# A change to a kernel

A Trainium2 kernel in Tile. Each change is traced through the code before it is run; then its result is given, and at the end why.

## The inputs

From the reference program:

~~~python
D_MODEL = 1024
BATCH = 1
SEQ = 1024
DEPTH = 1
GLA_HEADS = 4
GLA_DK = 64
GLA_DV = 128
GLA_KEY = GLA_HEADS * GLA_DK
GLA_VAL = GLA_HEADS * GLA_DV
GLA_RANK = 16
GLA_TAU = 16.0
GLA_CHUNK = 64
SGU_HEADS = 4
SGU_CHUNK = 128
SGU_W = 512
SGU_DH = SGU_W // SGU_HEADS
CONV_GROUPS = 4
CONV_W = 512
CONV_K = 3
N_BRANCH = 3
D_FF = 2816
FFN_CONV_K = 3
EPS = 1e-6
IN_SPLITS = (GLA_KEY, GLA_KEY, GLA_VAL, GLA_VAL, GLA_RANK, SGU_W, SGU_W, CONV_W, CONV_W, CONV_W, N_BRANCH * D_MODEL)
IN_COLS = 2 * GLA_KEY + 2 * GLA_VAL + GLA_RANK + 2 * SGU_W + 3 * CONV_W + N_BRANCH * D_MODEL
kernel_name = 'hybrid_gla_sgu_shortconv_convffn'
_first_inputs = setup_inputs
_narrow_inputs = setup_inputs
~~~

The reference program's inputs, by name, type and shape:

~~~text
x: float32 [1, 1024, 1024]
norm_mix: float32 [1, 1024]
w_in: float32 [1, 1024, 7184]
gla_w_alpha: float32 [1, 16, 256]
gla_b_alpha: float32 [1, 256]
gla_norm: float32 [1, 512]
gla_w_out: float32 [1, 512, 1024]
sgu_ln_g: float32 [1, 512]
sgu_ln_b: float32 [1, 512]
sgu_ws: float32 [1, 4, 128, 128]
sgu_bs: float32 [1, 4, 128]
sgu_w_out: float32 [1, 512, 1024]
conv_w: float32 [1, 3, 512]
conv_w_out: float32 [1, 512, 1024]
w_o: float32 [1, 1024, 1024]
norm_ffn: float32 [1, 1024]
ffn_w_up: float32 [1, 1024, 5632]
ffn_conv_w: float32 [1, 3, 5632]
ffn_conv_b: float32 [1, 5632]
ffn_w_down: float32 [1, 2816, 1024]
norm_final: float32 [1024]
~~~

## The kernel

This version passes the check below.

~~~python
from contextlib import ExitStack
import numpy as np
import concourse.bass as bass
import concourse.tile as tile
from concourse import mybir
from concourse._compat import with_exitstack
from concourse.masks import make_identity
F32 = mybir.dt.float32
F32R = mybir.dt.float32r
I32 = mybir.dt.int32
AF = mybir.ActivationFunctionType
ALU = mybir.AluOpType
P = 128
T = 1024
D = 1024
NK = D // P
NT = T // P
HALF = 512
D_FF = 2816
NF = D_FF // P
EPS = 1e-6
GROUPS = (6, 6, 6, 4)
C_Q, C_K, C_V, C_GO, C_AL, C_SU, C_SV, C_CB, C_CC, C_CX, C_GT = (
    0, 256, 512, 1024, 1536, 1552, 2064, 2576, 3088, 3600, 4112)
V_NM, V_NF, V_BA, V_GN, V_CW, V_FW, V_FB, V_N = 0, 8, 16, 18, 22, 34, 166, 210
def plan():
    names = ["wv0", "wv1", "wv2", "wv3"]
    names += ["cc0", "cx0", "cb0", "q0", "k0", "cc1", "cx1", "cb1", "q1", "k1",
              "cc2", "cx2", "cb2", "cc3", "cx3", "cb3"]
    def merge(b):
        r = []
        for dt in range(NK):
            r.append(f"gt{b}{dt}")
            if dt % 2 == 0:
                r.append(f"y{b}{dt}")
        return r
    names += merge(2) + [f"go{h}" for h in range(4)] + merge(0)
    names += ["sv0", "sv1", "sv2", "sv3"] + [f"su{h}" for h in range(4)] + merge(1)
    names += [f"wo{dt}" for dt in range(NK)]
    f0 = 0
    ups = []
    for gi, g in enumerate(GROUPS):
        ups.append([(f"fg{f}", f"fu{f}") for f in range(f0, f0 + g)])
        f0 += g
    for gi, g in enumerate(GROUPS):
        for f, pair in enumerate(ups[gi]):
            if gi == 0 or f > 0:
                names += list(pair)
        if gi + 1 < len(GROUPS):
            names += list(ups[gi + 1][0])
            names += [f"dn{gi}{dt}" for dt in range(NK)]
        else:
            names += [f"dr{f}" for f in range(f0 - g, f0)]
    return names
def width(name):
    if name.startswith("wv"):
        return 2 * 528
    if name.startswith("dn"):
        return GROUPS[int(name[2])] * P
    return 1024
def host_layout(inp):
    w_in = inp["w_in"][0]
    w_up = inp["ffn_w_up"][0]
    w_dn = inp["ffn_w_down"][0]
    outs = (inp["gla_w_out"][0], inp["sgu_w_out"][0], inp["conv_w_out"][0])
    cols = {"q": C_Q, "k": C_K, "go": C_GO, "su": C_SU, "cb": C_CB, "cc": C_CC, "cx": C_CX}
    def kt(w):
        n, c = w.shape
        return w.reshape(n // P, P, c).transpose(1, 0, 2).reshape(-1)
    starts = np.cumsum((0,) + GROUPS)
    parts = []
    for name in plan():
        if name[:2] == "wv":
            r = slice(256 * int(name[2]), 256 * int(name[2]) + 256)
            parts.append(kt(np.concatenate([w_in[r, C_AL:C_AL + 16], w_in[r, C_V:C_V + 512]], axis=1)))
        elif name[:2] == "sv":
            r = slice(256 * int(name[2]), 256 * int(name[2]) + 256)
            parts.append(kt(w_in[r, C_SV:C_SV + 512]))
        elif name[:2] == "gt":
            c = C_GT + int(name[2]) * D + int(name[3]) * P
            parts.append(kt(w_in[:, c:c + P]))
        elif name[:2] == "wo":
            c = int(name[2]) * P
            parts.append(kt(inp["w_o"][0][:, c:c + P]))
        elif name[:2] in ("fg", "fu"):
            c = int(name[2:]) * P + (D_FF if name[1] == "u" else 0)
            parts.append(kt(w_up[:, c:c + P]))
        elif name[:2] == "dn":
            g, c = int(name[2]), int(name[3]) * P
            parts.append(kt(w_dn[starts[g] * P:starts[g + 1] * P, c:c + P]))
        elif name[:2] == "dr":
            f = int(name[2:])
            parts.append(w_dn[f * P:f * P + P].reshape(-1))
        elif name[0] == "y":
            w = outs[int(name[1])]
            c = int(name[2]) * P
            parts.append(np.stack([w[:, c:c + P], w[:, c + P:c + 2 * P]])
                         .reshape(2, 4, P, P).transpose(2, 0, 1, 3).reshape(-1))
        else:
            h = int(name[-1])
            c = cols[name[:-1]] + h * P
            parts.append(kt(w_in[:, c:c + P]))
    wst = np.concatenate(parts)
    def pv(v):
        return v.reshape(-1, P).T
    fw, cw = inp["ffn_conv_w"][0], inp["conv_w"][0]
    vec = np.concatenate(
        [pv(inp["norm_mix"][0]), pv(inp["norm_ffn"][0]), pv(inp["gla_b_alpha"][0]), pv(inp["gla_norm"][0])]
        + [pv(cw[i]) for i in range(3)] + [pv(fw[i]) for i in range(3)] + [pv(inp["ffn_conv_b"][0])], axis=1)
    xt = inp["x"][0].reshape(NT, P, NK, P).transpose(0, 3, 2, 1)
    wst_t = inp["sgu_ws"][0].transpose(2, 0, 1)
    rows = np.concatenate([inp["sgu_ln_g"][0], inp["sgu_ln_b"][0], inp["sgu_bs"][0].reshape(-1), inp["norm_final"]])
    arr = {"wst": wst, "vec": vec, "xt": xt, "x": inp["x"][0], "ws": wst_t, "wal": inp["gla_w_alpha"][0], "rows": rows}
    return {k: np.ascontiguousarray(v) for k, v in arr.items()}
@with_exitstack
def trunk_kernel(ctx: ExitStack, tc: tile.TileContext, wst, vec, xt, x, ws, wal, rows, out):
    nc = tc.nc
    const = ctx.enter_context(tc.tile_pool(name="const", bufs=1))
    sm = ctx.enter_context(tc.tile_pool(name="sm", bufs=2))
    hpool = ctx.enter_context(tc.tile_pool(name="hpool", bufs=1))
    wpool = ctx.enter_context(tc.tile_pool(name="wpool", bufs=3))
    bpool = ctx.enter_context(tc.tile_pool(name="bpool", bufs=25))
    big = ctx.enter_context(tc.tile_pool(name="big", bufs=3, space=bass.MemoryType.PSUM))
    sml = ctx.enter_context(tc.tile_pool(name="sml", bufs=2, space=bass.MemoryType.PSUM))
    ctx.enter_context(tc.manual_schedule(engines={mybir.EngineType.SP}))
    def B(shape=(P, T), dt=F32, name="b"):
        return bpool.tile(list(shape), dt, name=name, tag="b")
    def PS():
        return big.tile([P, T], F32, name="ps", tag="ps")
    def PSS():
        return sml.tile([P, HALF], F32, name="pss", tag="pss")
    def f(ap):
        return ap.bitcast(F32)
    def mm(o, l, r, start, stop):
        nc.tensor.matmul(o, lhsT=l, rhs=r, start=start, stop=stop)
    names = plan()
    offs = {}
    o = 0
    for n in names:
        offs[n] = o
        o += P * width(n)
    shapes = {}
    ready = {}
    pos = [0]
    def prep_next():
        if pos[0] >= len(names):
            return
        n = names[pos[0]]
        pos[0] += 1
        w = width(n)
        raw = B((P, w), name="wbr") if n[:2] == "wv" else wpool.tile([P, w], F32, name="raw", tag="raw", bufs=2)
        nc.sync.dma_start(out=raw, in_=wst[offs[n]:offs[n] + P * w].rearrange("(p n) -> p n", p=P))
        if n[:2] in ("wv", "sv", "dr"):
            hi, lo = B((P, w), F32R, "wbh"), B((P, w), F32R, "wbl")
        else:
            hi = wpool.tile([P, w], F32R, name="whi", tag="whi")
            lo = wpool.tile([P, w], F32R, name="wlo", tag="wlo")
        nc.scalar.copy(hi, raw)
        eng = nc.vector if n in ("wv0", "wv2") else nc.gpsimd
        eng.tensor_tensor(lo, raw, f(hi), op=ALU.subtract)
        ready[n] = (hi, lo)
    def weights(n, ahead=2):
        i = names.index(n)
        while pos[0] < min(len(names), i + 1 + ahead):
            prep_next()
        return ready.pop(n)
    def kview(w, c=P):
        return tuple(t.rearrange("p (k c) -> p k c", c=c) for t in w)
    def dense(ps, w, mh, ml, halves=(0, 1), k0=0):
        hi, lo = w
        n = hi.shape[1]
        for k in range(n):
            for hf in halves:
                s = slice(hf * HALF, hf * HALF + HALF)
                mm(ps[:, s], hi[:, k], mh(k0 + k)[:, s], k == 0, False)
                mm(ps[:, s], hi[:, k], ml(k0 + k)[:, s], False, False)
                mm(ps[:, s], lo[:, k], mh(k0 + k)[:, s], False, k == n - 1)
    def split(t, eng=None):
        hi, lo = B(dt=F32R, name="hi"), B(dt=F32R, name="lo")
        nc.scalar.copy(hi, t)
        (eng or nc.vector).tensor_tensor(lo, t, f(hi), op=ALU.subtract)
        return hi, lo
    vecs = const.tile([P, V_N], F32, name="vecs")
    nc.sync.dma_start(out=vecs, in_=vec)
    eps = const.tile([P, 1], F32, name="eps")
    nc.vector.memset(eps, EPS)
    warm = const.tile([P, 1], F32, name="warm")
    nc.scalar.activation(warm, eps, AF.Sqrt)
    xps, xrows = [], []
    def load_x(c):
        xp = wpool.tile([P, NK, P], F32, name="xp", tag="wlo" if c % 2 else "whi")
        if c == 0:
            nc.sync.dma_start(out=xp[:, 0:4], in_=xt[c, :, 0:4])
            nc.sync.dma_start(out=xp[:, 4:8], in_=xt[c, :, 4:8])
        else:
            nc.sync.dma_start(out=xp, in_=xt[c])
        xps.append(xp)
    def load_rows(c):
        xr = B(name="xr")
        nc.sync.dma_start(out=xr, in_=x[c * P:c * P + P])
        xrows.append(xr)
    load_x(0)
    ident = const.tile([P, P], F32, name="ident")
    make_identity(nc, ident)
    ones = const.tile([P, P], F32, name="ones")
    nc.vector.memset(ones, 1.0)
    walpha = const.tile([16, 256], F32, name="walpha")
    mask = const.tile([P, P], F32, name="mask")
    nc.gpsimd.memset(mask, 1.0)
    nc.gpsimd.affine_select(mask, mask, pattern=[[1, P]], compare_op=ALU.is_ge, fill=0.0, base=0,
                            channel_multiplier=-1)
    nc.gpsimd.memset(mask[0:64, 64:128], 0.0)
    dec = const.tile([P, 2, 16], F32, name="dec")
    def col(i):
        return vecs[:, i:i + 1]
    h_hi = hpool.tile([P, NK, T], F32R, name="h_hi")
    h_lo = hpool.tile([P, NK, T], F32R, name="h_lo")
    rst = const.tile([P, NT], F32, name="rst")
    xhl = {}
    def scale_piece(c):
        xp = xps[c]
        eng = nc.vector if c < 2 else nc.gpsimd
        hi, lo = B((P, NK, P), F32R, "xgh"), B((P, NK, P), F32R, "xgl")
        parts = (slice(0, 4), slice(4, 8)) if c == 0 else (slice(0, 8),)
        for ks in parts:
            n = ks.stop - ks.start
            g = vecs[:, V_NM + ks.start:V_NM + ks.stop].unsqueeze(2).broadcast_to([P, n, P])
            eng.tensor_tensor(xp[:, ks], xp[:, ks], g, op=ALU.mult)
            nc.scalar.copy(hi[:, ks], xp[:, ks])
        for ks in parts:
            nc.vector.tensor_tensor(lo[:, ks], xp[:, ks], f(hi)[:, ks], op=ALU.subtract)
        xhl[c] = (xp, hi, lo)
    def rstd_of(rs, ps, n):
        nc.scalar.activation(rs, ps, AF.Sqrt, scale=1.0 / n, bias=eps)
        nc.vector.reciprocal(rs, rs)
    def spread(ps, j, r):
        mm(ps[:, j * P:j * P + P], r.broadcast_to([P, P]), ident, True, True)
    def rstd_piece(c):
        rs = rst[:, c:c + 1]
        nc.scalar.activation(xrows[c], xrows[c], AF.Square, accum_out=rs)
        rstd_of(rs, rs, D)
    spreads = {}
    def spread_piece(c):
        spreads[c] = PSS()
        spread(spreads[c], 0, rst[:, c:c + 1])
    def norm_piece(c):
        xg = xhl[c][0]
        cs = slice(c * P, c * P + P)
        ps = spreads.pop(c)
        nc.vector.tensor_tensor(xg, xg, ps[:, :P].unsqueeze(1).broadcast_to([P, NK, P]), op=ALU.mult)
        nc.scalar.copy(h_hi[:, :, cs], xg)
        nc.vector.tensor_tensor(h_lo[:, :, cs], xg, f(h_hi)[:, :, cs], op=ALU.subtract)
    def hh(k):
        return h_hi[:, k]
    def hl(k):
        return h_lo[:, k]
    vas = [B((P, 2, 528), name="va") for _ in range(4)]
    ET = mybir.EngineType
    ps = PSS()
    for _ in range(20):
        mm(ps[:, :P], ones, ones, True, True)
    with tc.manual_schedule(engines={ET.PE, ET.Activation, ET.DVE, ET.Pool}):
        scale_piece(0)
        wv = [kview(weights(f"wv{i}", 0), 528) for i in range(4)]
        load_rows(0)
        for c in (1, 2):
            load_x(c)
            load_rows(c)
        nc.sync.dma_start(out=walpha, in_=wal)
        scale_piece(1)
        rstd_piece(0)
        for c in range(NT):
            if c + 3 < NT:
                load_x(c + 3)
                load_rows(c + 3)
            _, xh, xl = xhl[c]
            ps = PS()
            for i, (q, part) in enumerate(((0, 0), (1, 0), (0, 1), (2, 0), (1, 1), (3, 0), (2, 1), (3, 1))):
                w = wv[q][part]
                for k in (2 * q, 2 * q + 1):
                    for o0, i0, n in ((0, 0, 272), (HALF, 272, 256)):
                        r = w[:, k % 2, i0:i0 + n]
                        mm(ps[:, o0:o0 + n], xh[:, k], r, i == 0 and k == 0, i == 7 and k == 7)
                        if part == 0:
                            mm(ps[:, o0:o0 + n], xl[:, k], r, False, False)
            spread_piece(c)
            if c + 2 < NT:
                scale_piece(c + 2)
            if c + 1 < NT:
                rstd_piece(c + 1)
            va = vas[c // 2]
            rs = rst[:, c:c + 1]
            nc.scalar.activation(va[:, c % 2, 0:272], ps[:, 0:272], AF.Copy, scale=rs)
            nc.scalar.activation(va[:, c % 2, 272:528], ps[:, HALF:HALF + 256], AF.Copy, scale=rs)
            norm_piece(c)
            if c > 4:
                prep_next()
    decays = {}
    def decay(p):
        ps = PS()
        for hf in range(2):
            s = slice(hf * HALF, hf * HALF + HALF)
            mm(ps[:, s], walpha[:, p * P:p * P + P], alrt[0:16, s], True, True)
        t1, t2 = B(name="t1"), B(name="t2")
        ba = col(V_BA + p)
        nc.scalar.activation(t2, ps, AF.Abs, bias=ba)
        nc.vector.tensor_scalar(t1, ps, ba, 0.0, op0=ALU.add, op1=ALU.min)
        nc.scalar.activation(t2, t2, AF.Exp, scale=-1.0)
        nc.scalar.activation(t2, t2, AF.Ln, bias=ones[:, 0:1])
        nc.vector.tensor_tensor(t1, t1, t2, op=ALU.subtract)
        reset = B(name="reset")
        nc.gpsimd.memset(reset, 1.0)
        nc.gpsimd.memset(reset.rearrange("p (n c) -> p n c", c=64)[:, :, 0:1], 0.0)
        b = B(name="cum")
        nc.vector.tensor_tensor_scan(b, reset, t1, 0.0, op0=ALU.mult, op1=ALU.add)
        b3 = b.rearrange("p (n c) -> p n c", c=64)
        ee = B(name="ee")
        nc.gpsimd.tensor_tensor(ee.rearrange("p (n c) -> p n c", c=64),
                                b3[:, :, 63:64].broadcast_to([P, 16, 64]), b3, op=ALU.subtract)
        nc.scalar.activation(dec[:, p], b3[:, :, 63], AF.Exp, scale=1.0 / 16.0)
        e1, e2 = B(name="e1"), B(name="e2")
        nc.scalar.activation(e1, b, AF.Exp, scale=1.0 / 16.0)
        nc.scalar.activation(e2, b, AF.Exp, scale=-1.0 / 16.0)
        nc.scalar.activation(ee, ee, AF.Exp, scale=1.0 / 16.0)
        decays[p] = (e1, e2, ee)
    qk = {}
    def qk_pair(p):
        e1, e2, ee = decays[p]
        w = kview(weights(f"q{p}"))
        ps = PS()
        dense(ps, w, hh, hl)
        nc.vector.scalar_tensor_tensor(e1, ps, 0.125, e1, op0=ALU.mult, op1=ALU.mult)
        w = kview(weights(f"k{p}"))
        ps = PS()
        dense(ps, w, hh, hl)
        nc.vector.tensor_tensor(e2, ps, e2, op=ALU.mult)
        nc.vector.tensor_tensor(ee, ps, ee, op=ALU.mult)
        qk[p] = (e1, e2, ee)
    ots = [None] * 4
    carry = {}
    def gla_unit(p, hf):
        q_t, k_t, k_e = qk[p]
        tk = [slice((hf * 4 + j) * P, (hf * 4 + j) * P + P) for j in range(4)]
        ps = PSS()
        for j in range(4):
            nc.tensor.transpose(out=ps[:, j * P:j * P + P], in_=k_e[:, tk[j]], identity=ident)
        kp = B((P, 4, P), name="kp")
        nc.scalar.copy(kp, ps.rearrange("p (j c) -> p j c", c=P))
        cps = [PSS(), PSS()]
        for j in range(4):
            c = hf * 4 + j
            va = vas[c // 2]
            for r in range(2):
                if c == 7 and r == 1:
                    continue
                rs = slice(r * 64, r * 64 + 64)
                for e in range(2):
                    h = p * 2 + e
                    mm(cps[r][e * 64:e * 64 + 64, j * P:j * P + P], kp[rs, j, e * 64:e * 64 + 64],
                       va[rs, c % 2, 16 + h * P:16 + h * P + P], True, True)
        st = carry.get(p)
        if st is None:
            st = B((P, 8, P), name="st")
        nx = B((P, 8, P), name="st") if hf == 0 else None
        for n in range(8):
            g = hf * 8 + n
            if g == 15:
                continue
            cs_ = cps[n % 2][:, (n // 2) * P:(n // 2) * P + P]
            dst = st[:, n + 1] if n < 7 else nx[:, 0]
            if g == 0:
                nc.vector.tensor_copy(dst, cs_)
            else:
                nc.vector.scalar_tensor_tensor(dst, st[:, n], dec[:, p, g:g + 1], cs_, op0=ALU.mult, op1=ALU.add)
        carry[p] = nx
        sps = [PSS(), PSS()]
        for j in range(4):
            for e in range(2):
                es = slice(e * 64, e * 64 + 64)
                mm(sps[e][:, j * P:j * P + P], k_t[es, tk[j]], q_t[es, tk[j]], True, True)
        scs = []
        for e in range(2):
            sc = B((P, 4, P), name="sc")
            nc.gpsimd.memset(sc, 0.0)
            nc.vector.copy_predicated(sc, mask.bitcast(I32).unsqueeze(1).broadcast_to([P, 4, P]),
                                      sps[e].rearrange("p (j c) -> p j c", c=P))
            scs.append(sc)
        for e in range(2):
            h = p * 2 + e
            es = slice(e * 64, e * 64 + 64)
            ps = PSS()
            for j in range(4):
                c = hf * 4 + j
                va = vas[c // 2]
                mm(ps[:, j * P:j * P + P], va[:, c % 2, 16 + h * P:16 + h * P + P], scs[e][:, j], True, False)
                for r in range(2):
                    if c == 0 and r == 0:
                        continue
                    n = 2 * j + r
                    mm(ps[:, n * 64:n * 64 + 64], st[es, n], q_t[es, c * P + r * 64:c * P + r * 64 + 64],
                       False, r == 1)
            if ots[h] is None:
                ots[h] = B(name="ot")
            nc.scalar.copy(ots[h][:, hf * HALF:hf * HALF + HALF], ps)
    yc = []
    cv = {}
    def conv_c(c):
        ps = PS()
        w = kview(weights(f"cc{c}"))
        dense(ps, w, hh, hl, halves=(0,))
        dense(ps, w, hh, hl, halves=(1,))
        cv[c] = B(name="cct")
        nc.scalar.copy(cv[c], ps)
    def conv_x(c):
        ps = PS()
        dense(ps, kview(weights(f"cx{c}")), hh, hl)
        z = B((P, T + 2), name="z")
        nc.gpsimd.memset(z[:, 0:2], 0.0)
        nc.vector.tensor_tensor(z[:, 2:T + 2], ps, cv[c], op=ALU.mult)
        y = B(name="y")
        nc.scalar.activation(y, z[:, 2:T + 2], AF.Identity, scale=col(V_CW + 8 + c))
        nc.vector.scalar_tensor_tensor(y, z[:, 1:T + 1], col(V_CW + 4 + c), y, op0=ALU.mult, op1=ALU.add)
        nc.vector.scalar_tensor_tensor(y, z[:, 0:T], col(V_CW + c), y, op0=ALU.mult, op1=ALU.add)
        cv[c] = y
    def conv_b(c):
        y = cv.pop(c)
        ps = PS()
        dense(ps, kview(weights(f"cb{c}")), hh, hl)
        nc.vector.tensor_tensor(y, ps, y, op=ALU.mult)
        yc.append(split(y))
    def conv(c):
        conv_c(c)
        conv_x(c)
        conv_b(c)
    conv_c(0)
    conv_x(0)
    alrt = B(name="alrt")
    for hf in range(2):
        ps = PSS()
        for j in range(4):
            c = hf * 4 + j
            nc.tensor.transpose(out=ps[0:16, j * P:j * P + P], in_=vas[c // 2][:, c % 2, 0:16], identity=ident)
        nc.scalar.copy(alrt[0:16, hf * HALF:hf * HALF + HALF], ps[0:16])
    decay(0)
    conv_b(0)
    qk_pair(0)
    gla_unit(0, 0)
    conv(1)
    gla_unit(0, 1)
    decay(1)
    qk_pair(1)
    gla_unit(1, 0)
    conv(2)
    gla_unit(1, 1)
    conv(3)
    ones_r = const.tile([P, P], F32R, name="ones_r")
    nc.vector.tensor_copy(ones_r, ones)
    def head_norm(h):
        sq = B(name="osq")
        nc.scalar.activation(sq, ots[h], AF.Square)
        hi, lo = split(sq)
        for hf in range(2):
            s = slice(hf * HALF, hf * HALF + HALF)
            ps = PSS()
            mm(ps, ones_r, hi[:, s], True, False)
            mm(ps, ones_r, lo[:, s], False, True)
            nc.scalar.activation(sq[:, s], ps, AF.Sqrt, scale=1.0 / P, bias=eps)
        nc.vector.reciprocal(sq, sq)
        nc.vector.scalar_tensor_tensor(ots[h], ots[h], col(V_GN + h), sq, op0=ALU.mult, op1=ALU.mult)
    for h in range(4):
        head_norm(h)
    merged = [None] * NK
    mhl = [None] * NK
    def merge(b, act):
        wy = None
        for dt in range(NK):
            ps = PS()
            dense(ps, kview(weights(f"gt{b}{dt}")), hh, hl)
            sg = B(name="sg")
            nc.scalar.activation(sg, ps, AF.Sigmoid)
            if dt % 2 == 0:
                wy = kview(weights(f"y{b}{dt}"))
            ps = PS()
            w = tuple(t[:, (dt % 2) * 4:(dt % 2) * 4 + 4] for t in wy)
            dense(ps, w, lambda k: act[k][0], lambda k: act[k][1])
            if b == 2:
                nc.vector.tensor_tensor(sg, ps, sg, op=ALU.mult)
                merged[dt] = sg
                continue
            nc.vector.tensor_tensor(sg, ps, sg, op=ALU.mult)
            m = merged[dt]
            if b == 0:
                nc.gpsimd.tensor_tensor(m, m, sg, op=ALU.add)
            else:
                nc.vector.tensor_tensor(m, m, sg, op=ALU.add)
                mhl[dt] = split(m)
    merge(2, yc)
    ya = []
    for h in range(4):
        ps = PS()
        dense(ps, kview(weights(f"go{h}")), hh, hl)
        sg = B(name="sgo")
        nc.scalar.activation(sg, ps, AF.Sigmoid)
        nc.vector.tensor_tensor(sg, ps, sg, op=ALU.mult)
        nc.vector.tensor_tensor(sg, sg, ots[h], op=ALU.mult)
        ya.append(split(sg))
    merge(0, ya)
    wsv = [kview(weights(f"sv{i}", 0), 512) for i in range(4)]
    lngb = B((P, 2, 512), name="lngb")
    nc.sync.dma_start(out=lngb.rearrange("p a c -> p (a c)"), in_=rows[0:1024].partition_broadcast(P))
    bst = B((P, 8, P), name="bst")
    nc.sync.dma_start(out=bst[:, 0:4].rearrange("p a c -> p (a c)"), in_=rows[1024:1536].partition_broadcast(P))
    nc.sync.dma_start(out=bst[:, 4:8], in_=ws)
    wsm = bst[:, 4:8]
    nc.gpsimd.affine_select(wsm, wsm, pattern=[[0, 4], [1, P]], compare_op=ALU.is_ge, fill=0.0, base=0,
                            channel_multiplier=-1)
    mvs = const.tile([P, NT, 2], F32, name="mvs")
    vns = [B((P, 2, 512), name="vn") for _ in range(4)]
    for c in range(NT):
        cs = slice(c * P, c * P + P)
        ps = PSS()
        for k in range(NK):
            hi, lo = wsv[k // 2]
            mm(ps, h_hi[:, k, cs], hi[:, k % 2], k == 0, False)
            mm(ps, h_hi[:, k, cs], lo[:, k % 2], False, False)
            mm(ps, h_lo[:, k, cs], hi[:, k % 2], False, k == NK - 1)
        vn = vns[c // 2][:, c % 2]
        nc.scalar.activation(vn, ps, AF.Gelu_apprx_tanh)
        st6 = sm.tile([P, 6], F32, name="st6")
        nc.vector.bn_stats(st6, vn)
        nc.vector.bn_aggr(mvs[:, c], st6)
    us = []
    for h in range(4):
        ps = PS()
        dense(ps, kview(weights(f"su{h}")), hh, hl)
        u = B(name="u")
        nc.scalar.activation(u, ps, AF.Gelu_apprx_tanh)
        us.append(u)
        if h == 0:
            rstd = const.tile([P, NT], F32, name="rstd")
            nc.scalar.activation(rstd, mvs[:, :, 1], AF.Sqrt, bias=eps)
            nc.vector.reciprocal(rstd, rstd)
            for c in range(NT):
                vn = vns[c // 2][:, c % 2]
                nc.vector.tensor_scalar(vn, vn, mvs[:, c, 0:1], rstd[:, c:c + 1], op0=ALU.subtract, op1=ALU.mult)
                nc.gpsimd.tensor_tensor(vn, vn, lngb[:, 0], op=ALU.mult)
                nc.gpsimd.tensor_tensor(vn, vn, lngb[:, 1], op=ALU.add)
    yb = []
    for h in range(4):
        ps = PS()
        for c in range(NT):
            mm(ps[:, c * P:c * P + P], vns[c // 2][:, c % 2, h * P:h * P + P], wsm[:, h], True, True)
        t = B(name="mx")
        nc.vector.tensor_tensor(t.rearrange("p (c t) -> p c t", t=P), ps.rearrange("p (c t) -> p c t", t=P),
                                bst[:, h].unsqueeze(1).broadcast_to([P, NT, P]), op=ALU.add)
        nc.vector.tensor_tensor(t, t, us[h], op=ALU.mult)
        yb.append(split(t))
    merge(1, yb)
    x2 = [None] * NK
    acc = B(name="acc")
    sums = [None, None]
    def wo_tile(dt, w, ps, halves):
        for hf in halves:
            dense(ps, w, lambda k: mhl[k][0], lambda k: mhl[k][1], halves=(hf,))
            s = slice(hf * HALF, hf * HALF + HALF)
            nc.vector.tensor_tensor(x2[dt][:, s], ps[:, s], x2[dt][:, s], op=ALU.add)
            if dt == 0:
                nc.scalar.activation(acc[:, s], x2[dt][:, s], AF.Square)
                continue
            sq = B((P, HALF), name="xsq")
            nc.scalar.activation(sq, x2[dt][:, s], AF.Square)
            eng = nc.gpsimd if dt < NK - 1 else nc.vector
            eng.tensor_tensor(acc[:, s], acc[:, s], sq, op=ALU.add)
            if dt == NK - 1:
                sums[hf] = PSS()
                for j in range(4):
                    mm(sums[hf][:, j * P:j * P + P], acc[:, hf * HALF + j * P:hf * HALF + j * P + P], ones, True, True)
    def load_x2(dt):
        x2[dt] = B(name="x2")
        nc.sync.dma_start(out=x2[dt].rearrange("p (c t) -> p c t", t=P), in_=xt[:, :, dt].rearrange("c p t -> p c t"))
    for dt in range(6):
        load_x2(dt)
        wo_tile(dt, kview(weights(f"wo{dt}")), PS(), (0, 1))
    load_x2(6)
    load_x2(7)
    w6, w7 = kview(weights("wo6")), kview(weights("wo7"))
    h_hi = hpool.tile([P, NK, T], F32R, name="h_hi")
    h_lo = hpool.tile([P, NK, T], F32R, name="h_lo")
    rst2 = const.tile([P, NT], F32, name="rst2")
    def norm_half(hf):
        s = slice(hf * HALF, hf * HALF + HALF)
        rs = rst2[:, hf * 4:hf * 4 + 4]
        rstd_of(rs, sums[hf].rearrange("p (j c) -> p j c", c=P)[:, :, 0], D)
        ps = PSS()
        for j in range(4):
            spread(ps, j, rst2[:, hf * 4 + j:hf * 4 + j + 1])
        for k in range(NK):
            t = B((P, HALF), name="h2")
            nc.vector.scalar_tensor_tensor(t, x2[k][:, s], col(V_NF + k), ps, op0=ALU.mult, op1=ALU.mult)
            nc.scalar.copy(h_hi[:, k, s], t)
            eng = nc.gpsimd if k % 2 else nc.vector
            eng.tensor_tensor(h_lo[:, k, s], t, f(h_hi)[:, k, s], op=ALU.subtract)
    p6, p7 = PS(), PS()
    wo_tile(6, w6, p6, (0,))
    wo_tile(7, w7, p7, (0,))
    wo_tile(6, w6, p6, (1,))
    norm_half(0)
    wo_tile(7, w7, p7, (1,))
    norm_half(1)
    def taps(ps, j):
        t = B(name="tap")
        nc.scalar.activation(t, ps, AF.Identity, scale=col(V_FW + 88 + j), bias=col(V_FB + j))
        nc.vector.scalar_tensor_tensor(t[:, 1:T], ps[:, 0:T - 1], col(V_FW + 44 + j), t[:, 1:T],
                                       op0=ALU.mult, op1=ALU.add)
        nc.vector.scalar_tensor_tensor(t[:, 2:T], ps[:, 0:T - 2], col(V_FW + j), t[:, 2:T],
                                       op0=ALU.mult, op1=ALU.add)
        return t
    act = {}
    def up_post(fi, pg, pu):
        tg = taps(pg, fi)
        nc.scalar.activation(tg, tg, AF.Silu)
        tu = taps(pu, NF + fi)
        nc.vector.tensor_tensor(tg, tg, tu, op=ALU.mult)
        act[fi] = split(tg)
    def up(fi):
        pg = PS()
        dense(pg, kview(weights(f"fg{fi}")), hh, hl)
        pu = PS()
        dense(pu, kview(weights(f"fu{fi}")), hh, hl)
        up_post(fi, pg, pu)
    wg0, wu0, wg1 = (kview(weights(n)) for n in ("fg0", "fu0", "fg1"))
    first = [PS(), PS(), PS()]
    for hf in range(2):
        for ps, w in zip(first, (wg0, wu0, wg1)):
            dense(ps, w, hh, hl, halves=(hf,))
    up_post(0, first[0], first[1])
    pu = PS()
    dense(pu, kview(weights("fu1")), hh, hl)
    up_post(1, first[2], pu)
    nfin = None
    f0 = 0
    for gi, g in enumerate(GROUPS):
        fs = list(range(f0, f0 + g))
        f0 += g
        for fi in fs:
            if fi not in act:
                up(fi)
        if gi + 1 < len(GROUPS):
            up(f0)
            for dt in range(NK):
                w = kview(weights(f"dn{gi}{dt}"))
                ps = PS()
                dense(ps, w, lambda k: act[fs[k]][0], lambda k: act[fs[k]][1])
                nc.vector.tensor_tensor(x2[dt], ps, x2[dt], op=ALU.add)
        else:
            wd = [weights(f"dr{fi}") for fi in fs]
            nfin = wpool.tile([P, D], F32, name="nfin", tag="wlo")
            nc.sync.dma_start(out=nfin, in_=rows[1536:2560].partition_broadcast(P))
            def tokens_major(c):
                ps = PS()
                for dt in range(NK):
                    nc.tensor.transpose(out=ps[:, dt * P:dt * P + P], in_=x2[dt][:, c * P:c * P + P], identity=ident)
                t = wpool.tile([P, D], F32, name="ot", tag="whi")
                nc.scalar.copy(t, ps)
                return t
            ot = tokens_major(0)
            for c in range(NT):
                cs = slice(c * P, c * P + P)
                ps = PS()
                fs_ = sm.tile([P, 4], F32, name="fss")
                sq = wpool.tile([P, D], F32, name="fsq", tag="raw", bufs=2)
                for hf in range(2):
                    s = slice(hf * HALF, hf * HALF + HALF)
                    for i, fi in enumerate(fs):
                        a, l = act[fi]
                        hi, lo = wd[i]
                        mm(ps[:, s], a[:, cs], hi[:, s], i == 0, False)
                        mm(ps[:, s], a[:, cs], lo[:, s], False, False)
                        mm(ps[:, s], l[:, cs], hi[:, s], False, i == g - 1)
                    nc.vector.tensor_tensor(ot[:, s], ps[:, s], ot[:, s], op=ALU.add)
                    nc.scalar.activation(sq[:, s], ot[:, s], AF.Square, accum_out=fs_[:, hf:hf + 1])
                    nc.vector.tensor_tensor(ot[:, s], ot[:, s], nfin[:, s], op=ALU.mult)
                nxt = tokens_major(c + 1) if c + 1 < NT else None
                nc.vector.tensor_tensor(fs_[:, 2:3], fs_[:, 0:1], fs_[:, 1:2], op=ALU.add)
                rstd_of(fs_[:, 2:3], fs_[:, 2:3], D)
                nc.scalar.activation(ot[:, 0:HALF], ot[:, 0:HALF], AF.Copy, scale=fs_[:, 2:3])
                nc.sync.dma_start(out=out[cs, 0:HALF], in_=ot[:, 0:HALF])
                nc.vector.tensor_scalar(ot[:, HALF:D], ot[:, HALF:D], fs_[:, 2:3], None, op0=ALU.mult)
                nc.sync.dma_start(out=out[cs, HALF:D], in_=ot[:, HALF:D])
                ot = nxt
_ORDER = ("wst", "vec", "xt", "x", "ws", "wal", "rows")
def kernel(**inputs):
    import concourse.bacc as _bacc
    import concourse.tile as _tile
    from concourse import mybir as _mybir
    from concourse.bass_utils import run_bass_kernel_spmd as _run
    laid = host_layout({k: np.asarray(v) for k, v in inputs.items()})
    nc = _bacc.Bacc("TRN2", target_bir_lowering=False, num_devices=1)
    arrays, args = {}, []
    for name in _ORDER:
        a = laid[name]
        arrays[f"in_{name}"] = a
        args.append(nc.dram_tensor(f"in_{name}", a.shape, _mybir.dt.from_np(a.dtype), kind="ExternalInput").ap())
    args.append(nc.dram_tensor("out_0", (T, D), _mybir.dt.float32, kind="ExternalOutput").ap())
    with _tile.TileContext(nc) as tc:
        trunk_kernel(tc, *args)
    r = _run(nc, [arrays], core_ids=[0])
    return r.results[0]["out_0"].reshape(1, T, D)
~~~

## The check

Each version is built for the chip and then run in the instruction-level simulator with its race detector on. The run must end, and the outputs must be finite and agree with the reference within bounds. A version can fail by a data race, a semaphore race, a deadlock, NaN or inf, wrong values, a read of memory that it has not written, or a refusal by the build. The simulator fills memory that was never written with NaN and refuses most reads of bytes that still belong to an earlier tile. Tile gives a tile its slot at its first write; tiles of one tag take their slots in the order in which the code first writes them, while other ready work may be reordered; a deadlock over slots is found when the kernel is built.

## Change 1, to the kernel above

~~~diff
--- before.py
+++ after.py
@@ -119,10 +119,10 @@
     sm = ctx.enter_context(tc.tile_pool(name="sm", bufs=2))
     hpool = ctx.enter_context(tc.tile_pool(name="hpool", bufs=1))
     wpool = ctx.enter_context(tc.tile_pool(name="wpool", bufs=3))
-    bpool = ctx.enter_context(tc.tile_pool(name="bpool", bufs=25))
+    bpool = ctx.enter_context(tc.tile_pool(name="bpool", bufs=24))
     big = ctx.enter_context(tc.tile_pool(name="big", bufs=3, space=bass.MemoryType.PSUM))
     sml = ctx.enter_context(tc.tile_pool(name="sml", bufs=2, space=bass.MemoryType.PSUM))
-    ctx.enter_context(tc.manual_schedule(engines={mybir.EngineType.SP}))
+    ctx.enter_context(tc.manual_schedule(engines={mybir.EngineType.SP, mybir.EngineType.PE}))
     def B(shape=(P, T), dt=F32, name="b"):
         return bpool.tile(list(shape), dt, name=name, tag="b")
     def PS():
@@ -166,6 +166,18 @@
         return ready.pop(n)
     def kview(w, c=P):
         return tuple(t.rearrange("p (k c) -> p k c", c=c) for t in w)
+    side = []
+    clock = [0]
+    def later(delay, step):
+        side.append((delay, step))
+    def tick():
+        clock[0] += 1
+        if side and clock[0] >= side[0][0]:
+            clock[0] = 0
+            side.pop(0)[1]()
+    def flush():
+        while side:
+            side.pop(0)[1]()
     def dense(ps, w, mh, ml, halves=(0, 1), k0=0):
         hi, lo = w
         n = hi.shape[1]
@@ -175,6 +187,7 @@
                 mm(ps[:, s], hi[:, k], mh(k0 + k)[:, s], k == 0, False)
                 mm(ps[:, s], hi[:, k], ml(k0 + k)[:, s], False, False)
                 mm(ps[:, s], lo[:, k], mh(k0 + k)[:, s], False, k == n - 1)
+            tick()
     def split(t, eng=None):
         hi, lo = B(dt=F32R, name="hi"), B(dt=F32R, name="lo")
         nc.scalar.copy(hi, t)
@@ -259,7 +272,7 @@
     ps = PSS()
     for _ in range(20):
         mm(ps[:, :P], ones, ones, True, True)
-    with tc.manual_schedule(engines={ET.PE, ET.Activation, ET.DVE, ET.Pool}):
+    with tc.manual_schedule(engines={ET.Activation, ET.DVE, ET.Pool}):
         scale_piece(0)
         wv = [kview(weights(f"wv{i}", 0), 528) for i in range(4)]
         load_rows(0)
@@ -267,8 +280,8 @@
             load_x(c)
             load_rows(c)
         nc.sync.dma_start(out=walpha, in_=wal)
+        rstd_piece(0)
         scale_piece(1)
-        rstd_piece(0)
         for c in range(NT):
             if c + 3 < NT:
                 load_x(c + 3)
@@ -341,51 +354,53 @@
     def gla_unit(p, hf):
         q_t, k_t, k_e = qk[p]
         tk = [slice((hf * 4 + j) * P, (hf * 4 + j) * P + P) for j in range(4)]
-        ps = PSS()
-        for j in range(4):
-            nc.tensor.transpose(out=ps[:, j * P:j * P + P], in_=k_e[:, tk[j]], identity=ident)
         kp = B((P, 4, P), name="kp")
-        nc.scalar.copy(kp, ps.rearrange("p (j c) -> p j c", c=P))
-        cps = [PSS(), PSS()]
-        for j in range(4):
-            c = hf * 4 + j
-            va = vas[c // 2]
-            for r in range(2):
-                if c == 7 and r == 1:
-                    continue
-                rs = slice(r * 64, r * 64 + 64)
-                for e in range(2):
-                    h = p * 2 + e
-                    mm(cps[r][e * 64:e * 64 + 64, j * P:j * P + P], kp[rs, j, e * 64:e * 64 + 64],
-                       va[rs, c % 2, 16 + h * P:16 + h * P + P], True, True)
-        st = carry.get(p)
-        if st is None:
-            st = B((P, 8, P), name="st")
-        nx = B((P, 8, P), name="st") if hf == 0 else None
-        for n in range(8):
-            g = hf * 8 + n
-            if g == 15:
-                continue
-            cs_ = cps[n % 2][:, (n // 2) * P:(n // 2) * P + P]
-            dst = st[:, n + 1] if n < 7 else nx[:, 0]
-            if g == 0:
-                nc.vector.tensor_copy(dst, cs_)
-            else:
-                nc.vector.scalar_tensor_tensor(dst, st[:, n], dec[:, p, g:g + 1], cs_, op0=ALU.mult, op1=ALU.add)
-        carry[p] = nx
-        sps = [PSS(), PSS()]
-        for j in range(4):
-            for e in range(2):
-                es = slice(e * 64, e * 64 + 64)
-                mm(sps[e][:, j * P:j * P + P], k_t[es, tk[j]], q_t[es, tk[j]], True, True)
-        scs = []
-        for e in range(2):
+        scs, sts = [], []
+        def keys():
+            ps = PSS()
+            for j in range(4):
+                nc.tensor.transpose(out=ps[:, j * P:j * P + P], in_=k_e[:, tk[j]], identity=ident)
+            nc.scalar.copy(kp, ps.rearrange("p (j c) -> p j c", c=P))
+        def scores(e):
+            es = slice(e * 64, e * 64 + 64)
+            ps = PSS()
+            for j in range(4):
+                mm(ps[:, j * P:j * P + P], k_t[es, tk[j]], q_t[es, tk[j]], True, True)
             sc = B((P, 4, P), name="sc")
             nc.gpsimd.memset(sc, 0.0)
             nc.vector.copy_predicated(sc, mask.bitcast(I32).unsqueeze(1).broadcast_to([P, 4, P]),
-                                      sps[e].rearrange("p (j c) -> p j c", c=P))
+                                      ps.rearrange("p (j c) -> p j c", c=P))
             scs.append(sc)
-        for e in range(2):
+        def states():
+            cps = [PSS(), PSS()]
+            for j in range(4):
+                c = hf * 4 + j
+                va = vas[c // 2]
+                for r in range(2):
+                    if c == 7 and r == 1:
+                        continue
+                    rs = slice(r * 64, r * 64 + 64)
+                    for e in range(2):
+                        h = p * 2 + e
+                        mm(cps[r][e * 64:e * 64 + 64, j * P:j * P + P], kp[rs, j, e * 64:e * 64 + 64],
+                           va[rs, c % 2, 16 + h * P:16 + h * P + P], True, True)
+            st = carry.get(p)
+            if st is None:
+                st = B((P, 8, P), name="st")
+            nx = B((P, 8, P), name="st") if hf == 0 else None
+            for n in range(8):
+                g = hf * 8 + n
+                if g == 15:
+                    continue
+                cs_ = cps[n % 2][:, (n // 2) * P:(n // 2) * P + P]
+                dst = st[:, n + 1] if n < 7 else nx[:, 0]
+                if g == 0:
+                    nc.vector.tensor_copy(dst, cs_)
+                else:
+                    nc.vector.scalar_tensor_tensor(dst, st[:, n], dec[:, p, g:g + 1], cs_, op0=ALU.mult, op1=ALU.add)
+            carry[p] = nx
+            sts.append(st)
+        def outputs(e):
             h = p * 2 + e
             es = slice(e * 64, e * 64 + 64)
             ps = PSS()
@@ -397,11 +412,17 @@
                     if c == 0 and r == 0:
                         continue
                     n = 2 * j + r
-                    mm(ps[:, n * 64:n * 64 + 64], st[es, n], q_t[es, c * P + r * 64:c * P + r * 64 + 64],
+                    mm(ps[:, n * 64:n * 64 + 64], sts[0][es, n], q_t[es, c * P + r * 64:c * P + r * 64 + 64],
                        False, r == 1)
             if ots[h] is None:
                 ots[h] = B(name="ot")
             nc.scalar.copy(ots[h][:, hf * HALF:hf * HALF + HALF], ps)
+        later(3, keys)
+        later(1, lambda: scores(0))
+        later(2, lambda: scores(1))
+        later(2, states)
+        later(5, lambda: outputs(0))
+        later(2, lambda: outputs(1))
     yc = []
     cv = {}
     def conv_c(c):
@@ -432,48 +453,52 @@
         conv_c(c)
         conv_x(c)
         conv_b(c)
-    conv_c(0)
-    conv_x(0)
-    alrt = B(name="alrt")
-    for hf in range(2):
+    def alr_half(hf):
         ps = PSS()
         for j in range(4):
             c = hf * 4 + j
             nc.tensor.transpose(out=ps[0:16, j * P:j * P + P], in_=vas[c // 2][:, c % 2, 0:16], identity=ident)
         nc.scalar.copy(alrt[0:16, hf * HALF:hf * HALF + HALF], ps[0:16])
-    decay(0)
-    conv_b(0)
+    alrt = B(name="alrt")
+    later(2, lambda: alr_half(0))
+    later(2, lambda: alr_half(1))
+    later(4, lambda: decay(0))
+    conv(0)
     qk_pair(0)
     gla_unit(0, 0)
+    later(0, lambda: decay(1))
     conv(1)
     gla_unit(0, 1)
-    decay(1)
     qk_pair(1)
     gla_unit(1, 0)
     conv(2)
     gla_unit(1, 1)
     conv(3)
+    flush()
     ones_r = const.tile([P, P], F32R, name="ones_r")
     nc.vector.tensor_copy(ones_r, ones)
     def head_norm(h):
         sq = B(name="osq")
         nc.scalar.activation(sq, ots[h], AF.Square)
         hi, lo = split(sq)
-        for hf in range(2):
+        def means(hf):
             s = slice(hf * HALF, hf * HALF + HALF)
             ps = PSS()
             mm(ps, ones_r, hi[:, s], True, False)
             mm(ps, ones_r, lo[:, s], False, True)
             nc.scalar.activation(sq[:, s], ps, AF.Sqrt, scale=1.0 / P, bias=eps)
-        nc.vector.reciprocal(sq, sq)
-        nc.vector.scalar_tensor_tensor(ots[h], ots[h], col(V_GN + h), sq, op0=ALU.mult, op1=ALU.mult)
-    for h in range(4):
-        head_norm(h)
+            if hf == 1:
+                nc.vector.reciprocal(sq, sq)
+                nc.vector.scalar_tensor_tensor(ots[h], ots[h], col(V_GN + h), sq, op0=ALU.mult, op1=ALU.mult)
+        later(5, lambda: means(0))
+        later(1, lambda: means(1))
     merged = [None] * NK
     mhl = [None] * NK
     def merge(b, act):
         wy = None
         for dt in range(NK):
+            if b == 2 and dt < 4:
+                head_norm(dt)
             ps = PS()
             dense(ps, kview(weights(f"gt{b}{dt}")), hh, hl)
             sg = B(name="sg")
@@ -557,24 +582,19 @@
         yb.append(split(t))
     merge(1, yb)
     x2 = [None] * NK
-    acc = B(name="acc")
-    sums = [None, None]
+    acc = const.tile([P, T], F32, name="acc")
     def wo_tile(dt, w, ps, halves):
+        dense(ps, w, lambda k: mhl[k][0], lambda k: mhl[k][1], halves=halves)
         for hf in halves:
-            dense(ps, w, lambda k: mhl[k][0], lambda k: mhl[k][1], halves=(hf,))
             s = slice(hf * HALF, hf * HALF + HALF)
             nc.vector.tensor_tensor(x2[dt][:, s], ps[:, s], x2[dt][:, s], op=ALU.add)
             if dt == 0:
                 nc.scalar.activation(acc[:, s], x2[dt][:, s], AF.Square)
                 continue
-            sq = B((P, HALF), name="xsq")
+            sq = sm.tile([P, HALF], F32, name="xsq", tag="half")
             nc.scalar.activation(sq, x2[dt][:, s], AF.Square)
-            eng = nc.gpsimd if dt < NK - 1 else nc.vector
+            eng = nc.gpsimd if dt < NK - 2 else nc.vector
             eng.tensor_tensor(acc[:, s], acc[:, s], sq, op=ALU.add)
-            if dt == NK - 1:
-                sums[hf] = PSS()
-                for j in range(4):
-                    mm(sums[hf][:, j * P:j * P + P], acc[:, hf * HALF + j * P:hf * HALF + j * P + P], ones, True, True)
     def load_x2(dt):
         x2[dt] = B(name="x2")
         nc.sync.dma_start(out=x2[dt].rearrange("p (c t) -> p c t", t=P), in_=xt[:, :, dt].rearrange("c p t -> p c t"))
@@ -587,15 +607,18 @@
     h_hi = hpool.tile([P, NK, T], F32R, name="h_hi")
     h_lo = hpool.tile([P, NK, T], F32R, name="h_lo")
     rst2 = const.tile([P, NT], F32, name="rst2")
+    def norm_sums(hf):
+        ps = PSS()
+        for j in range(4):
+            mm(ps[:, j * P:j * P + P], acc[:, hf * HALF + j * P:hf * HALF + j * P + P], ones, True, True)
+        rstd_of(rst2[:, hf * 4:hf * 4 + 4], ps.rearrange("p (j c) -> p j c", c=P)[:, :, 0], D)
     def norm_half(hf):
         s = slice(hf * HALF, hf * HALF + HALF)
-        rs = rst2[:, hf * 4:hf * 4 + 4]
-        rstd_of(rs, sums[hf].rearrange("p (j c) -> p j c", c=P)[:, :, 0], D)
         ps = PSS()
         for j in range(4):
             spread(ps, j, rst2[:, hf * 4 + j:hf * 4 + j + 1])
         for k in range(NK):
-            t = B((P, HALF), name="h2")
+            t = sm.tile([P, HALF], F32, name="h2", tag="half")
             nc.vector.scalar_tensor_tensor(t, x2[k][:, s], col(V_NF + k), ps, op0=ALU.mult, op1=ALU.mult)
             nc.scalar.copy(h_hi[:, k, s], t)
             eng = nc.gpsimd if k % 2 else nc.vector
@@ -603,10 +626,13 @@
     p6, p7 = PS(), PS()
     wo_tile(6, w6, p6, (0,))
     wo_tile(7, w7, p7, (0,))
+    later(5, lambda: norm_sums(0))
+    later(3, lambda: norm_half(0))
     wo_tile(6, w6, p6, (1,))
-    norm_half(0)
     wo_tile(7, w7, p7, (1,))
-    norm_half(1)
+    flush()
+    later(5, lambda: norm_sums(1))
+    later(3, lambda: norm_half(1))
     def taps(ps, j):
         t = B(name="tap")
         nc.scalar.activation(t, ps, AF.Identity, scale=col(V_FW + 88 + j), bias=col(V_FB + j))
~~~

### Trace

1. The diff, hunk by hunk.
- `bpool` goes from 25 slots to 24. The outer `manual_schedule` gains PE.
- `side`, `clock`, `later`, `tick` and `flush` are added, and `dense` calls `tick()` once per k.
- The inner `manual_schedule` drops PE. `rstd_piece(0)` moves ahead of `scale_piece(1)`.
- `gla_unit` becomes six deferred steps using tags `b` and `pss`.
- The `alrt` halves and both `decay` calls are deferred, and `flush()` follows `conv(3)`.
- `head_norm` defers `means` and is called inside `merge(2)` for dt 0..3.
- `acc` moves to `const`. `xsq` and `h2` move to `sm`, tag `half`, 2 slots.
- `sums` becomes `norm_sums`. The last norms are deferred.

2. Is each deferred step traced before its consumer? In `conv(0)`, `conv_c` gives 16 ticks. `alr_half(0)` fires at tick 2, `alr_half(1)` at 4 and `decay(0)` at 8. `qk_pair(0)` reads `decays[0]` only after 32 ticks. The clock then keeps counting on an empty list, so later heads fire early: for `gla_unit(0, 0)` `keys` fires at tick 1 of `conv(1)`, scores at 2 and 4, `states` at 6, outputs at 11 and 13, and `decay(1)` at 14. `qk[0]` is complete by then, and `qk_pair(1)` comes after 32 ticks, so both dictionaries are filled in time.

3. Middle and last units: unit (0,1) runs in the 16 ticks of `qk_pair(1)` and ends at 13. Unit (1,0) runs in `conv(2)`, unit (1,1) in `conv(3)`, with `flush()` behind. `carry[p]` set by `states` at hf=0 is read by the next unit's `states`, which is always later in the list. `sts[0]` is appended before `outputs` reads it. The lambdas carry constant e, and p, hf are arguments, so no late binding bites.

4. Can a step inside an open `dense` group damage its PSUM sum? The Trainium skill's PSUM page says a first matmul clears written-bits over its whole bank and written quadrants. Side steps write `PSS()` or a separate `PS()` tile, and big uses 3×2 banks, sml 2 banks, 8 in all. None shares a bank with the open `ps`. `decay` needs one more `ps` slot beside the open one, and three exist. `states` takes both `pss` slots. Every earlier `pss` tile's ACT or DVE reader depends only on earlier PE work, so in-order PE has no cycle there.

5. Startup slots: `wv` hi/lo hold 8, with up to 4 raws, xg 2 and xr 3: 17. At c=4 the count is 8 + 6 xg + 3 va + about 3 xr = 20. Moving `rstd_piece(0)` only frees `xr0` sooner. It reads `xrows[0]`, loaded by `load_rows(0)` above it. Whether the inner manual set adds to or replaces the outer one is not printed; data dependencies are tracked either way.

6. GLA slots: during `conv(1)`, 4 va, 3 qk, 2 yc, carry 1, ots 2, alrt 1 make 13. With the decay's tiles and `cct` this stays near 20. In unit (1,1): 4 + 3 + 6 + 1 + 4 = 18, plus kp and two sc = 21.

7. Merge slots. In `merge(2)`, yc 8 + ots 4 + merged 8 = 20, and at dt 3: 12 + 3 + 3 + sg = 19. In `merge(0)`: 16 + sv0, sv1 (4) + two sg = 22. The sv stage: merged 8 + sv 8 + lngb, bst 2 + vns 4 = 22; `u` can wait for sv to be freed by earlier matmuls. The yb stage peaks near 22.

8. Does `merge(1)` exceed 24? At dt=6 the split has m6 and m7 2 + mhl 12 + yb 8 = 22, and hi, lo make 24; sg has been consumed. At dt=7: m7 1 + mhl 14 + yb 8 = 23, and sg makes 24. The last y dense then frees yb before the final hi, lo. It fits exactly.

9. W_o slots: mhl 16 + x2 8 = 24 exactly. The old code also had `acc` and `xsq`, 26 against 25. That is resolved because its PE was not manual: the remaining matmuls could run ahead and free mhl. The new PE is ordered, but `acc` and `xsq` have left tag `b`, so the ordered matmuls need no further b slot.

10. FFN slots: x2 8 + act 12 + tg, tu 2 = 22; split reaches 23 after tu goes. Act of seven is 14 + 8 = 22 during dn. Those matmuls precede the next `up` on PE, and free 12. Last group: x2 8 + act 8 + four dr pairs 8 = 24, with tg and tu gone. It fits.

11. Space in bytes, tiles rounded to 32. const: 864 + 32 + 32 + 512 + 512 + 1024 + 512 + 128 + 32 + 512 + 64 + 32 + 32 = 4288, plus acc 4096 = 8384. sm: 128 + 2×2048 = 4224. hpool 65536. wpool 8×4096 = 32768. bpool 24×4224 = 101376. Total 212288. The Trainium skill's SBUF page gives about 208 KiB usable, 212992. The margin is a few hundred bytes.

12. Head norms: `head_norm(dt)` queues two means, and 8 + 4 ticks per dt exceed the 6 asked. hi, lo, sq are written before `means` reads them. `ones_r` is written before `merge(2)`. `means(1)` rescales `ots[h]` well before the `go` loop reads it.

13. Final norm order: at `wo_tile(6, ..., (1,))` the clock is already high, so `norm_sums(0)` fires at tick 1 and `norm_half(0)` at tick 4. Both halves-0 of tiles 6 and 7 have been traced, including acc. `norm_half(0)` reads only half 0 of x2. The new `h_hi` first write waits for old readers, all in `merge(1)` or before. The `half` tag puts these h2 tiles before the xsq of half 1; h2 depends on PE steps placed before that dense finishes, so no cycle forms.

14. `norm_sums(1)` and `norm_half(1)` fire within 8 ticks of the 24 that `first` spends on hf=0. The hf=1 dense, reading half 1 of `h_hi`, is traced afterwards. Three `ps` slots are held and the norms use `pss`, so nothing blocks.

15. New operands: `acc` and `half` tiles are SBUF for ACT, DVE and Pool; no Pool instruction has a PSUM input. Score copies keep shape [128,4,128].

16. Forecast: the riskiest access is the b slot in `merge(1)` and at `load_x2(7)`, full at 24; moving `acc` and `xsq` out closes it. The margin of a few hundred bytes is the remaining risk. No failing line was found.

Verdict before the run: it passes the check (chance of passing: 86 in 100).

### Result

The version passed the check.

## Why change 1 passed

A near version deadlocked:

~~~text
DeadlockException: Deadlock detected!
Tile x2_5425 (needed by I-5426, InstDMACopy from kernel.py::600) is waiting for a slot of tag 'b' of pool 'bpool' (bufs=24); all of that tag's slots are held by acc_5036, hi_4398, hi_4486, hi_4580, hi_4668, hi_4762, hi_4850, hi_4944, hi_5032, lo_4399, lo_4487, lo_4581, lo_4669, lo_4763, lo_4851, lo_4945, lo_5033, x2_5037, x2_5098, x2_5163, x2_5228, x2_5293, x2_5358, x2_5423.
If the tiles on a line above must be live at the same time, raise bufs= for their tag or give some of them another tag.
  line 731, in kernel: with _tile.TileContext(nc) as tc:
~~~

From that version to this one:

~~~diff
--- before.py
+++ after.py
@@ -583,5 +583,5 @@
     merge(1, yb)
     x2 = [None] * NK
-    acc = B(name="acc")
+    acc = const.tile([P, T], F32, name="acc")
     def wo_tile(dt, w, ps, halves):
         dense(ps, w, lambda k: mhl[k][0], lambda k: mhl[k][1], halves=halves)
~~~

The tightest place is `load_x2(7)`. All sixteen `mhl` tiles are still live there, and eight `x2` tiles make 24, exactly `bufs=24`. They stay live because PE now follows the written order. `norm_sums(0)` fires after the first k of `wo_tile(6, w6, p6, (1,))`, and its matmuls read `acc`, which needs half 0 of `x2[7]`. The matmuls that finish with `mhl`, in the rest of that dense and in `wo_tile(7, w7, p7, (1,))`, stand behind it. So `x2[7]` must get its slot before any `mhl` tile is freed.

The line that keeps this right is `acc = const.tile([P, T], F32, name="acc")`. In the near version `acc = B(name="acc")` took a slot of tag `b`. Its message lists `acc_5036`, eight `hi`, eight `lo` and seven `x2`, 24 holders, with `x2_5425` waiting at its DMA. The counts come from the message. The cycle through `norm_sums(0)` comes from the code and is likely, since the message names holders but not PE's wait. The rule, that a tile waits until a slot of its tag is free, is in the message.

The move costs 4096 bytes per partition. The total of 212288 bytes stays 704 under the SBUF page's approximate 208 KiB.

On a chip. No chip run of this version is shown, and a pass in the simulator leaves that open.

The trace in hindsight. Step 9 decided it: "mhl 16 + x2 8 = 24 exactly", with `acc` and `xsq` out of tag `b`. The near version's message confirms that one more tile there deadlocks. Step 9 did not spell out the cycle; the PE order in step 13 supplies it.

Step 16 is false where it covers `merge(1)`: "moving `acc` and `xsq` out closes it". Neither is written until `wo_tile`, after `merge(1)`. The 24 there is closed by step 8, where the `yb` tiles are freed before the last split.

Step 9's account of the old kernel, that matmuls "could run ahead", is inference. Step 5 left the nesting of the two `manual_schedule` calls open; the pass shows that it does no harm in this check. The pass also settles that the 212288 bytes of step 11 build.

To carry over. When an engine is put under manual order and reductions are placed among its matmuls, count the tiles of the tag that must be live before the reduction can run, an accumulator included, against `bufs`.
